# A change to a kernel

A Trainium2 kernel in Tile for eight cores. Each change is traced through the code before it is run; then its result is given, and at the end why.

## The inputs

From the reference program:

~~~python
D_MODEL = 1024
BATCH = 1
SEQ = 256
DEPTH = 2
EPS = 1e-6
GM_WIDTH = 512
GM_GROUPS = 4
GM_GROUP_DIM = GM_WIDTH // GM_GROUPS
GM_CHUNK = 128
SSM_INNER = 1024
SSM_HEAD_DIM = 64
SSM_HEADS = SSM_INNER // SSM_HEAD_DIM
SSM_GROUPS = 2
SSM_STATE = 128
SSM_CONV = 4
SSM_CONV_DIM = SSM_INNER + 2 * SSM_GROUPS * SSM_STATE
SSM_CHUNK = 128
DA_HEADS = 4
DA_HEAD_DIM = 64
DA_V_DIM = 2 * DA_HEAD_DIM
DA_QK_WIDTH = DA_HEADS * 2 * DA_HEAD_DIM
DA_WIDTH = DA_HEADS * DA_V_DIM
ROPE_DIM = DA_HEAD_DIM // 4
ROPE_THETA = 500000.0
Q_BLOCK = 128
N_BRANCH = 3
IN_SIZES = (GM_WIDTH, GM_WIDTH, SSM_INNER, SSM_CONV_DIM, SSM_HEADS, DA_QK_WIDTH, DA_QK_WIDTH, DA_WIDTH, N_BRANCH * D_MODEL)
IN_DIM = sum(IN_SIZES)
FFN_DIM = 2816
FFN_CONV = 3
kernel_name = 'hybrid_gmlp_ssd_diffattn_block'
~~~

The reference program's inputs, by name, type and shape, before any split over the cores:

~~~text
x: bfloat16 [1, 256, 1024]
attn_norm_g: bfloat16 [2, 1024]
w_in: bfloat16 [2, 1024, 8208]
gm_v_norm_g: bfloat16 [2, 512]
gm_w_s: bfloat16 [2, 4, 128, 128]
gm_b_s: bfloat16 [2, 4, 128]
ssm_conv_w: bfloat16 [2, 1536, 4]
ssm_conv_b: bfloat16 [2, 1536]
ssm_dt_bias: bfloat16 [2, 16]
ssm_a_log: bfloat16 [2, 16]
ssm_d: bfloat16 [2, 16]
ssm_norm_g: bfloat16 [2, 1024]
da_q_norm_g: bfloat16 [2, 64]
da_k_norm_g: bfloat16 [2, 64]
da_lambda: bfloat16 [2, 4, 64]
da_subln_g: bfloat16 [2, 128]
w_branch_a: bfloat16 [2, 512, 1024]
w_branch_b: bfloat16 [2, 1024, 1024]
w_branch_c: bfloat16 [2, 512, 1024]
w_out: bfloat16 [2, 1024, 1024]
ffn_norm_g: bfloat16 [2, 1024]
ffn_w_up: bfloat16 [2, 1024, 5632]
ffn_conv_w: bfloat16 [2, 5632, 3]
ffn_conv_b: bfloat16 [2, 5632]
ffn_w_down: bfloat16 [2, 2816, 1024]
~~~

## The kernel

This version passes the check below. Parts that the changes do not touch are left out, as marked.

~~~python
import contextlib
import math
import numpy as np
import ml_dtypes
import concourse.bass as bass
from concourse import mybir
AF = mybir.ActivationFunctionType
ALU = mybir.AluOpType
BF = mybir.dt.bfloat16
F32 = mybir.dt.float32
EPS = 1e-6
L = 2
GROUPS = [list(range(8))]
GC = 0.7978845608028654
def input_shard_spec():
    return {}
def _consts():
    U = np.triu(np.ones((128, 128), np.float32))
    ident = np.eye(128, dtype=np.float32)
# ... lines 20 to 22 left out
    cos, sin = np.cos(ang).astype(np.float32), np.sin(ang).astype(np.float32)
    tab = np.concatenate([cos, cos, -sin, sin], axis=1).reshape(2, 128, 32).transpose(1, 0, 2).reshape(128, 64)
    return np.concatenate([ident, U], axis=1).astype(ml_dtypes.bfloat16), np.ascontiguousarray(tab, dtype=np.float32)
def kernel(tc, ins, outs):
    nc = tc.nc
    ins = {k: v[tuple(slice(None) for _ in v.shape)] for k, v in ins.items()}
    V, S, G, T = nc.vector, nc.scalar, nc.gpsimd, nc.tensor
    X = mybir.AxisListType.X
    cb_np, cf_np = _consts()
    cb_d = nc.inline_tensor(cb_np, name="cbf")
    cf_d = nc.inline_tensor(cf_np, name="cf32")
    pid = nc.sync.partition_id()
    with contextlib.ExitStack() as es:
# ... lines 36 to 38 left out
        pr_ = es.enter_context(tc.psum_pool(name="psr", bufs=1))
        def ps(shape, dt=F32):
            return pp.tile(shape, dt, name="p", tag="p")
        def sb(shape, dt, name, bufs=1):
            return wk.tile(shape, dt, name=name, tag=name, bufs=bufs)
        def P(shape, dt, name, tag=None):
            return pool.tile(shape, dt, name=name, tag=tag) if tag else pool.tile(shape, dt, name=name)
        def bcast(src):
            return src.partition_broadcast(128)
        sd = nc.sync.dma_start
        x_in = ins["x"]
        xt = P([128, 2, 1024], BF, "xt", "big1")
        for c in range(2):
            sd(out=xt[:, c, :], in_=x_in[0, 128 * c:128 * c + 128, :])
        cbt = P([128, 1024], BF, "cbt")
        nc.scalar.dma_start(out=cbt[:, 0:256], in_=cb_d[:, :])
# ... lines 55 to 73 stand in the diff
        def win_tiles(l):
            return dict(wdt=P([128, 8, 2], BF, f"wdt{l}"), wt=P([128, 8, 512], BF, f"wt{l}"),
                        wx=P([128, 8, 384], BF, f"wx{l}", "wx"), wz=P([128, 8, 128], BF, f"wz{l}", "wz"),
                        wg=P([128, 8, 384], BF, f"wg{l}", "wg"))
        def load_win(l, W, params):
            w = ins["w_in"][l].rearrange("(k p) c -> p k c", p=128)
            def d(o, off, n, pieces):
                st = 8 // pieces
                for i in range(pieces):
                    sd(out=o[:, st * i:st * i + st], in_=w[:, st * i:st * i + st, bass.ds(off, n)])
            big, small = (1, 1) if l == 0 else (4, 2)
            hd = (pid // 2) * 128
            wt, wx, wg = W["wt"], W["wx"], W["wg"]
            grp = pid // 4
            par = []
            if params:
                cbv = ins["ssm_conv_b"]
                offs = (pid * 128, grp * 128 + 1024, grp * 128 + 1280)
# ... lines 92 to 109 stand in the diff
                for _ in range(n):
# ... lines 111 to 136 stand in the diff
            wac = P([128, 8, 128], BF, f"wac{l}")
            wb = P([128, 8, 128], BF, f"wb{l}")
            wo = P([128, 1024], BF, f"wo{l}")
            cs = bass.ds(pid * 128, 128)
            for i in range(4):
                k2 = slice(2 * i, 2 * i + 2)
                sd(out=wb[:, k2], in_=ins["w_branch_b"][l].rearrange("(k p) c -> p k c", p=128)[:, k2, cs])
            for i in range(2):
                k4 = slice(4 * i, 4 * i + 4)
                sd(out=wac[0:64, k4], in_=ins["w_branch_a"][l].rearrange("(k p) c -> p k c", p=64)[:, k4, cs])
                sd(out=wac[64:128, k4], in_=ins["w_branch_c"][l].rearrange("(k p) c -> p k c", p=64)[:, k4, cs])
            for i in range(2):
                sd(out=wo[:, 512 * i:512 * i + 512], in_=ins["w_out"][l, cs, 512 * i:512 * i + 512])
# ... lines 150 to 167 left out
        sd(out=x32[:], in_=x_in[0, bass.ds(pid * 32, 32), :])
# ... lines 169 to 181 left out
        NS = 12
        hT = [P([128, 8, 256], BF, f"hT{l}") for l in range(L)]
        b = dict(
                st=P([128, 8, 2], F32, "stR"),
                oa=P([128, 8, 256], BF, "oaR"),
# ... lines 187 to 194 left out
        bufs = [b] * L
# ... lines 196 to 200 left out
        cc = es.enter_context(tc.collective(replica_groups=GROUPS, shared_outs=shared, sems=NS * L))
        es.enter_context(tc.manual_schedule(engines={E.PE, E.Activation, E.DVE, E.Pool}))
        def gather(dst, src, sem, pat="R P F -> S P R F"):
            inc = cc.remote_dma_broadcast_einops(dst, src, remote_sem=sem, repeat=pat)
            return lambda: cc.wait_inc(sem, inc, acquire=[dst])
        def a2a(dst, src, sem):
            inc = cc.remote_dma_broadcast_einops(dst, src, remote_sem=sem, rearrange="R P S F -> S P R F")
            return lambda: cc.wait_inc(sem, inc, acquire=[dst])
# ... lines 209 to 212 left out
        onesrow = P([1, 256], BF, "onesrow")
# ... lines 214 to 221 left out
        G.memset(cbt[:, 384:512], 0.0)
        G.memset(cbt[:, 768:1024], 0.0)
        def act_rsqrt(out, in_, n, shape, name):
            t = sb(shape, F32, "rl_" + name)
            S.activation(t[:], in_, AF.Ln, bias=epst[:, 0:1], scale=1.0 / n)
            S.activation(out, t[:], AF.Exp, scale=-0.5)
        def pool_rsqrt(out, ss, eps):
            G.tensor_scalar(out=ss[:], in0=ss[:], scalar1=eps, scalar2=None, op0=ALU.add)
            G.tensor_tensor(out=out[:], in0=ss[:], in1=mhalf[:], op=ALU.pow)
        def warm(n):
            if n == 0:
                return
            p = ps([128, 512])
            for _ in range(n):
# ... lines 236 to 244 stand in the diff
        S.activation(junk[:, 0, :], xt[:, 0, :], AF.Square, accum_out=ss0[:, 0:1])
        V.scalar_tensor_tensor(out=junk[:, 1, :], in0=xt[:, 1, :], scalar=1.0, in1=xt[:, 1, :], op0=ALU.mult, op1=ALU.mult, accum_out=ss0[:, 1:2])
        act_rsqrt(rs0[:], ss0[:], 1024, [128, 2], "x")
# ... lines 248 to 257 stand in the diff
                for c in range(2):
                    T.matmul(p[:, i, 128 * c:128 * c + 128], lhsT=xt[:, c, 128 * (2 * q + i):128 * (2 * q + i) + 128], rhs=dgx[:, c, :], start=True, stop=True)
            for i in range(2):
                k = 2 * q + i
                if k in (0, 2, 4, 6):
                    S.activation(hT[0][:, k, :], p[:, i, :], AF.Copy, scale=attn_g[:, 0, k:k + 1])
                else:
                    V.tensor_scalar(out=hT[0][:, k, :], in0=p[:, i, :], scalar1=attn_g[:, 0, k:k + 1], scalar2=None, op0=ALU.mult)
        lam_init = [0.8 - 0.6 * math.exp(-0.3 * l) for l in range(L)]
        ropeA = P([128, L, 2, 4, 64], BF, "ropeA")
# ... lines 268 to 315 stand in the diff
            V.tensor_copy(dtbf[:].rearrange("p l h -> p (l h)"), p[:, 0:4])
            S.activation(aneg[:].rearrange("p l h -> p (l h)"), p[:, 4:8], AF.Exp)
            V.tensor_scalar(out=aneg[:], in0=aneg[:], scalar1=-1.0, scalar2=None, op0=ALU.mult)
        def setup_misc():
            p = ps([128, 256])
            T.matmul(p[:], lhsT=onesrow[0:1, 0:128], rhs=prw[0:1, 256:512], start=True, stop=True)
            V.tensor_scalar(out=vgh[:].rearrange("p l c -> p (l c)"), in0=p[:, 0:128], scalar1=0.5 * math.sqrt(512.0), scalar2=None, op0=ALU.mult)
            for l in range(L):
                V.tensor_scalar(out=sgf[:, l], in0=p[:, 128 + 64 * l:192 + 64 * l], scalar1=(1.0 - lam_init[l]) * math.sqrt(128.0), scalar2=None, op0=ALU.mult)
            lamv = prw[0:1, 512:1024].rearrange("o (l v c) -> o l v c", l=L, v=4)
            t1 = sb([1, L, 2, 64], F32, "lm1")
            V.tensor_tensor(out=t1[:], in0=lamv[:, :, 0::2, :], in1=lamv[:, :, 1::2, :], op=ALU.mult)
            t2 = sb([1, L, 2], F32, "lm2")
            V.tensor_reduce(out=t2[:], in_=t1[:], axis=X, op=ALU.add)
            t3 = sb([1, L, 2], F32, "lm3")
            S.activation(t3[:], t2[:], AF.Exp)
            t4 = sb([1, L], F32, "lm4")
            for l in range(L):
                V.scalar_tensor_tensor(out=t4[:, l:l + 1], in0=t3[:, l, 1:2], scalar=-lam_init[l], in1=t3[:, l, 0:1], op0=ALU.add, op1=ALU.subtract)
            q = ps([128, L])
            T.matmul(q[:], lhsT=onesf[:], rhs=t4[:], start=True, stop=True)
            V.tensor_copy(nlam[:], q[:])
# ... lines 338 to 341 left out
        def sum_norm_send(bufs2, waits, rscale, xc, gcol, dst, sem, fill, xname):
# ... lines 343 to 363 left out
            w = gather(dst[:], hs[:], sem, "R P k t -> S P k (R t)")
            warm(fill[1])
            return x1, w
        def evac(dst, q, p):
            o = dst[:, :, 2 * (q % 2):2 * (q % 2) + 2, :].rearrange("p s k t -> p k s t")
            i_ = p[:].rearrange("p k (s t) -> p k s t", s=8)
            if q % 2 == 0:
                S.copy(o, i_)
            else:
                V.tensor_copy(o, i_)
        def layer(l, xc, wait_h, hooks, late_setup):
            sems = cc.sems[NS * l:NS * l + NS]
            B = bufs[l]
            W = win[l]
            wdt, wt, wx, wz, wg = (W[n] for n in ("wdt", "wt", "wx", "wz", "wg"))
            wac, wb, wo = br[l]
            wup, wd = ff[l]
# ... lines 381 to 451 stand in the diff
                xp[i] = ps([128, 256])
                for k in range(8):
                    T.matmul(xp[i][:], lhsT=wx[:, k, 128 * i:128 * i + 128], rhs=h[:, k, :], start=(k == 0), stop=(k == 7))
            xs = [sb([128, 256], BF, f"xs{i}") for i in range(3)]
# ... lines 456 to 491 stand in the diff
                for m in range(2):
                    T.matmul(psc[m][:, csl[c]], lhsT=ident, rhs=negm if c == 0 else znegm, start=True, stop=False)
# ... lines 494 to 506 stand in the diff
                    V.tensor_reduce(out=nmx[:, c, m:m + 1], in_=psc[m][:, csl[c]], axis=X, op=ALU.max, negate=True)
            Pm = [sb([128, 2, 128], BF, "P0"), sb([128, 2, 256], BF, "P1")]
            sm = sb([128, 2, 2], F32, "sm")
            def pexp(c, m):
# ... lines 511 to 546 stand in the diff
                V.reciprocal(rsm[:, c, :], sm[:, c, :])
                V.tensor_scalar(out=dg[:, 2 * c, :], in0=ident, scalar1=rsm[:, c, 0:1], scalar2=None, op0=ALU.mult)
                V.tensor_scalar(out=dg[:, 2 * c + 1, :], in0=ident, scalar1=rsm[:, c, 1:2], scalar2=nlam[:, l:l + 1], op0=ALU.mult, op1=ALU.mult)
# ... lines 550 to 596 stand in the diff
            rsv = sb([128, 2], F32, "rsv")
# ... lines 598 to 605 stand in the diff
            S.copy(prev[:].rearrange("p h d -> p (h d)"), pst[:])
            py = ps([128, 256])
            for hh in range(2):
                o = py[64 * hh:64 * hh + 64, :]
                tp = (0, 64 * hh)
# ... lines 611 to 629 stand in the diff
            gate(1)
            psy = ps([128, 2])
            for c in range(2):
                T.matmul(psy[:, c:c + 1], lhsT=ysq[:, 128 * c:128 * c + 128], rhs=ones[:, 0:1], start=True, stop=True)
# ... lines 634 to 647 stand in the diff
            gate_tanh(2)
            hooks[2]()
            w_yz()
            Pb = ps([128, 256])
            for k in range(8):
                T.matmul(Pb[:], lhsT=wb[:, k, :], rhs=B["yz"][:, k, :], start=(k == 0), stop=(k == 7))
            w_sy()
            sty = sb([128, 2], F32, "sty")
            V.tensor_reduce(out=sty[:], in_=B["sy"][:].rearrange("p r c -> p c r"), axis=X, op=ALU.add)
# ... lines 657 to 666 left out
                    T.matmul(p[:], lhsT=wac[r, k, :], rhs=B["oa"][r, k, :], start=(k == 0), stop=(k == 7), tile_position=(64 * i, 0))
# ... lines 668 to 685 left out
            for q in range(4):
                evac(mS[q // 2], q, pw[q])
                if q % 2 == 1:
                    wm[q // 2] = a2a(B[f"m{q // 2}"][:], mS[q // 2][:].rearrange("p s k t -> p s (k t)"), sems[4 + q // 2])
            S.preload_act_table_set("natural_log_exp_and_others")
            warm(8)
            x1, w_h2 = sum_norm_send((B["m0"], B["m1"]), wm, 0.5, xc, ffn_g[:, l], B["h2"], sems[6], (2, 10), "x1")
            S.preload_act_table_set("silu_and_others")
            if l == 1:
# ... lines 695 to 701 left out
                w_xo = a2a(xoR[:], xo[:], sems[9])
# ... lines 703 to 724 left out
            if l == 0:
# ... lines 726 to 731 left out
                for q in range(4):
                    evac(rS[q // 2], q, pd[q])
                    if q % 2 == 1:
                        wr[q // 2] = a2a(B[f"rs{q // 2}"][:], rS[q // 2][:].rearrange("p s k t -> p s (k t)"), sems[7 + q // 2])
                S.preload_act_table_set("natural_log_exp_and_others")
                warm(8)
                return sum_norm_send((B["rs0"], B["rs1"]), wr, 1.0, x1, attn_g[:, 1], hT[1], sems[9], (2, 10), "x2")
# ... lines 739 to 744 left out
            for c in range(2):
# ... lines 746 to 748 left out
                wr[c] = a2a(B[f"rs{c}"][:], rS[:], sems[7 + c])
            w_xo()
            wo_ = []
            for c in range(2):
# ... lines 753 to 756 left out
                for r in range(8):
                    T.matmul(pf[:], lhsT=ident, rhs=B[f"rs{c}"][:, r, :], start=False, stop=(r == 7))
                of = sb([128, 128], BF, f"of{c}")
                if c == 0:
                    S.copy(of[:], pf[:])
                else:
                    V.tensor_copy(of[:], pf[:])
                wo_.append(gather(outR[c][:], of[:], sems[10 + c], "R P F -> S P (R F)"))
# ... lines 765 to 780 stand in the diff
            for k in range(8):
                T.transpose(pxr[:, k, :], x32[:, 128 * k:128 * k + 128], ident[0:32, 0:32])
            V.tensor_copy(xres[:], pxr[:])
            setup_gw(1)
        def late(l):
            for src, dst in ((fcw, fcwf), (fcb, fcbf)):
                V.tensor_copy(dst[:, l, :, 0:2], src[:, l, :, 0:2])
                V.tensor_copy(dst[0:96, l, :, 2], src[0:96, l, :, 2])
            if l == 0:
                setup_conv(1)
# ... lines 791 to 798 stand in the diff
        load_fconv(1)
        ff[1] = load_ffn(1)
        layer(1, x2, w_h, (nop, nop, nop), lambda: late(1))
~~~

## The check

Each version is built for the chip and then run in the instruction-level simulator with its race detector on. The run must end, and the outputs must be finite and agree with the reference within bounds. A version can fail by a data race, a semaphore race, a deadlock, NaN or inf, wrong values, a read of memory that it has not written, or a refusal by the build. The simulator fills memory that was never written with NaN and refuses most reads of bytes that still belong to an earlier tile. Tile gives a tile its slot at its first write; tiles of one tag take their slots in the order in which the code first writes them, while other ready work may be reordered; a deadlock over slots is found when the kernel is built. The race detector takes semaphore waits and drains, with what follows from them, as order. Queue order serves between TensorE's matmuls and transposes, except in the row-tile case below; on another engine it does not order a compute instruction's write after an earlier compute instruction's read, whatever the distance. It also counts as data races, when nothing orders them, two engines on one PSUM bank and 32-partition quadrant, reads included; two matmuls from different row tiles of one tiling mode into one bank and quadrant; and two Pool instructions in which different Q7 cores both read or both write the same 16 partitions, the cores being counted from each operand's start partition. A wait on an engine's compute instruction covers its earlier compute instructions. Most reads of SBUF or PSUM bytes last written under another tensor's name are refused, padding included.

## Change 1, to the kernel above

~~~diff
--- before.py
+++ after.py
@@ -55,19 +55,15 @@
         ident, Ub, ones = (cbt[:, 128 * i:128 * i + 128] for i in range(3))
         negm, znegm, negL = cbt[:, 512:640], cbt[:, 384:640], cbt[:, 640:768]
         Zid = cbt[0:32, 768:992]
-        pida = nc.scalar.partition_id()
-        rows = P([36, 128], BF, "rows")
+        rows = P([32, 128], BF, "rows")
         nc.scalar.dma_start(out=rows[0:16, :], in_=ins["attn_norm_g"].rearrange("l (k c) -> (l k) c", c=128))
         nc.scalar.dma_start(out=rows[16:32, :], in_=ins["ffn_norm_g"].rearrange("l (k c) -> (l k) c", c=128))
-        nc.scalar.dma_start(out=rows[32:34, :], in_=ins["ssm_norm_g"][:, bass.ds(pida * 128, 128)])
-        nc.scalar.dma_start(out=rows[34:36, :], in_=ins["gm_b_s"][:, bass.ds(pida // 2, 1), :].rearrange("l o t -> (l o) t"))
+        rows2 = P([6, 128], BF, "rows2")
         tabt = P([128, 64], F32, "tabt")
-        nc.scalar.dma_start(out=tabt[:], in_=cf_d[:, :])
         tab = tabt[:].rearrange("p (c s j) -> p c s j", c=2, s=2)
-        Uf = P([128, 128], F32, "Uf")
         prw = P([1, 1036], BF, "prw")
         cw = P([128, 3, L, 4], BF, "cw")
-        brow = P([1, L, 3, 128], BF, "brow")
+        brow = P([1, L, 2, 128], BF, "brow")
         gws = P([128, L, 128], BF, "gws")
         def row(a, n, src):
             sd(out=prw[0:1, a:a + n].rearrange("o (l c) -> o l c", l=L), in_=src.partition_broadcast(1))
@@ -92,18 +88,21 @@
                 par = [
                     lambda: row(0, 128, ins["da_q_norm_g"]),
                     lambda: row(128, 128, ins["da_k_norm_g"]),
+                    lambda: sd(out=cw[:, 1], in_=ins["ssm_conv_w"][:, bass.ds(offs[1], 128), :].rearrange("l c k -> c l k")),
+                    lambda: sd(out=tabt[:], in_=cf_d[:, :]),
+                    lambda: sd(out=cw[:, 2], in_=ins["ssm_conv_w"][:, bass.ds(offs[2], 128), :].rearrange("l c k -> c l k")),
+                    lambda: sd(out=cw[:, 0], in_=ins["ssm_conv_w"][:, bass.ds(offs[0], 128), :].rearrange("l c k -> c l k")),
                     lambda: row(1024, 4, ins["ssm_dt_bias"][:, bass.ds(pid * 2, 2)]),
                     lambda: row(1028, 4, ins["ssm_a_log"][:, bass.ds(pid * 2, 2)]),
-                    lambda: sd(out=cw[:, 1], in_=ins["ssm_conv_w"][:, bass.ds(offs[1], 128), :].rearrange("l c k -> c l k")),
-                    lambda: sd(out=cw[:, 2], in_=ins["ssm_conv_w"][:, bass.ds(offs[2], 128), :].rearrange("l c k -> c l k")),
-                    lambda: sd(out=cw[:, 0], in_=ins["ssm_conv_w"][:, bass.ds(offs[0], 128), :].rearrange("l c k -> c l k")),
-                    lambda: sd(out=brow[:, :, 1], in_=cbv[:, bass.ds(offs[1], 128)].partition_broadcast(1)),
-                    lambda: sd(out=brow[:, :, 2], in_=cbv[:, bass.ds(offs[2], 128)].partition_broadcast(1)),
-                    lambda: sd(out=brow[:, :, 0], in_=cbv[:, bass.ds(offs[0], 128)].partition_broadcast(1)),
+                    lambda: sd(out=prw[0:1, 512:1024].rearrange("o (l v c) -> o l v c", l=L, v=4), in_=ins["da_lambda"].partition_broadcast(1)),
                     lambda: row(256, 128, ins["gm_v_norm_g"][:, bass.ds(pid * 64, 64)]),
+                    lambda: row(384, 128, ins["da_subln_g"][:, bass.ds((pid % 2) * 64, 64)]),
                     lambda: row(1032, 4, ins["ssm_d"][:, bass.ds(pid * 2, 2)]),
-                    lambda: row(384, 128, ins["da_subln_g"][:, bass.ds((pid % 2) * 64, 64)]),
-                    lambda: sd(out=prw[0:1, 512:1024].rearrange("o (l v c) -> o l v c", l=L, v=4), in_=ins["da_lambda"].partition_broadcast(1)),
+                    lambda: sd(out=rows2[0:2, :], in_=ins["ssm_norm_g"][:, bass.ds(pid * 128, 128)]),
+                    lambda: sd(out=rows2[2:4, :], in_=ins["gm_b_s"][:, bass.ds(pid // 2, 1), :].rearrange("l o t -> (l o) t")),
+                    lambda: sd(out=rows2[4:6, :], in_=cbv[:, bass.ds(offs[0], 128)]),
+                    lambda: sd(out=brow[:, :, 0], in_=cbv[:, bass.ds(offs[1], 128)].partition_broadcast(1)),
+                    lambda: sd(out=brow[:, :, 1], in_=cbv[:, bass.ds(offs[2], 128)].partition_broadcast(1)),
                     lambda: sd(out=gws[:], in_=ins["gm_w_s"][:, bass.ds(pid // 2, 1), :, :].rearrange("l o t s -> t (l o) s")),
                 ]
             def p(n=1):
@@ -111,26 +110,25 @@
                     if par:
                         par.pop(0)()
             d(wt[:, :, 0:128], hd + 3600, 128, big)
-            p()
+            p(3)
             d(wt[:, :, 128:256], hd + 4112, 128, big)
-            p()
+            p(3)
+            d(W["wdt"][:], pid * 2 + 3584, 2, 1)
+            p(1)
             d(wt[:, :, 256:320], hd + 4624 + 64 - (pid % 2) * 64, 64, small)
+            p(2)
             d(wt[:, :, 320:384], pid * 64 + 4624, 64, small)
-            p()
+            p(2)
             d(wt[:, :, 384:448], pid * 64 + 512, 64, small)
-            p()
+            p(2)
             d(wt[:, :, 448:512], pid * 64, 64, small)
-            p()
-            d(W["wdt"][:], pid * 2 + 3584, 2, 1)
-            p()
-            d(wx[:, :, 128:256], grp * 128 + 3072, 128, big)
-            p(2)
-            d(wx[:, :, 256:384], grp * 128 + 3328, 128, big)
             p(2)
             d(wx[:, :, 0:128], pid * 128 + 2048, 128, big)
             p(2)
+            d(wx[:, :, 128:256], grp * 128 + 3072, 128, big)
+            p(9)
+            d(wx[:, :, 256:384], grp * 128 + 3328, 128, big)
             d(W["wz"][:], pid * 128 + 1024, 128, big)
-            p(9)
             for i in range(3):
                 d(wg[:, :, 128 * i:128 * i + 128], pid * 128 + (5136 + 1024 * i), 128, big)
         def load_branch(l):
@@ -236,9 +234,9 @@
                 T.matmul(p[:], lhsT=ident, rhs=cbt[:, 0:512], start=True, stop=True)
         S.preload_act_table_set("natural_log_exp_and_others")
         warm(6)
-        pcol = ps([128, 36], BF)
-        T.transpose(pcol[:], rows[:], ident[0:36, 0:36])
-        cols = P([128, 36], F32, "cols")
+        pcol = ps([128, 32], BF)
+        T.transpose(pcol[:], rows[:], ident[0:32, 0:32])
+        cols = P([128, 32], F32, "cols")
         ss0 = P([128, 2], F32, "ss0")
         rs0 = P([128, 2], F32, "rs0")
         junk = sb([128, 2, 1024], BF, "junk")
@@ -248,10 +246,10 @@
         warm(4)
         attn_g = cols[:, 0:16].rearrange("p (l k) -> p l k", l=L)
         ffn_g = cols[:, 16:32].rearrange("p (l k) -> p l k", l=L)
+        V.tensor_copy(cols[:], pcol[:])
         dgx = P([128, 2, 128], BF, "dgx")
         for c in range(2):
             V.tensor_scalar(out=dgx[:, c, :], in0=ident, scalar1=rs0[:, c:c + 1], scalar2=None, op0=ALU.mult)
-        V.tensor_copy(cols[:], pcol[:])
         for q in range(4):
             p = ps([128, 2, 256])
             for i in range(2):
@@ -268,48 +266,51 @@
         ropeB = P([128, L, 2, 4, 16], F32, "ropeB")
         identf = P([128, 128], F32, "identf")
         def setup_rope(l):
-            for q in range(2):
-                A = sb([128, 64], F32, f"rA{q}")
-                G.tensor_scalar(out=A[:], in0=pbs[:, 128 * q + 64 * l:128 * q + 64 * l + 64], scalar1=0.125 if q == 0 else 1.0, scalar2=None, op0=ALU.mult)
-                for c in range(2):
-                    rA, rB = ropeA[:, l, c, 2 * q:2 * q + 2, :], ropeB[:, l, c, 2 * q:2 * q + 2, :]
-                    cos, sin = tab[:, c, 0, :], tab[:, c, 1, :]
-                    bc = lambda a, n: a.unsqueeze(1).to_broadcast([128, 2, n])
-                    G.tensor_copy(rA[:, :, 16:64], bc(A[:, 16:64], 48))
-                    G.tensor_tensor(out=rA[:, :, 0:16], in0=bc(A[:, 0:16], 16), in1=bc(cos, 16), op=ALU.mult)
-                    G.tensor_tensor(out=rB[:, :, 0:8], in0=bc(A[:, 8:16], 8), in1=bc(sin[:, 0:8], 8), op=ALU.mult)
-                    G.tensor_tensor(out=rB[:, :, 8:16], in0=bc(A[:, 0:8], 8), in1=bc(sin[:, 8:16], 8), op=ALU.mult)
+            A = sb([128, 2, 64], F32, "rA")
+            G.tensor_copy(A[:], pbs[:].rearrange("p (q l d) -> p l q d", q=2, l=L)[:, l])
+            for c in range(2):
+                rA = ropeA[:, l, c].rearrange("p (q m) d -> p q m d", q=2)
+                rB = ropeB[:, l, c].rearrange("p (q m) d -> p q m d", q=2)
+                cos, sin = tab[:, c, 0, :], tab[:, c, 1, :]
+                bA = lambda a, b: A[:, :, a:b].unsqueeze(2).to_broadcast([128, 2, 2, b - a])
+                bT = lambda t, n: t.unsqueeze(1).unsqueeze(1).to_broadcast([128, 2, 2, n])
+                G.tensor_copy(rA[:, :, :, 16:64], bA(16, 64))
+                G.tensor_tensor(out=rA[:, :, :, 0:16], in0=bA(0, 16), in1=bT(cos, 16), op=ALU.mult)
+                G.tensor_tensor(out=rB[:, :, :, 0:8], in0=bA(8, 16), in1=bT(sin[:, 0:8], 8), op=ALU.mult)
+                G.tensor_tensor(out=rB[:, :, :, 8:16], in0=bA(0, 8), in1=bT(sin[:, 8:16], 8), op=ALU.mult)
         pbs = P([128, 256], F32, "pbs")
         ppr = ps([128, 256])
         T.matmul(ppr[:], lhsT=onesrow[0:1, 0:128], rhs=prw[0:1, 0:256], start=True, stop=True)
-        V.tensor_copy(pbs[:], ppr[:])
+        V.tensor_scalar(out=pbs[:, 0:128], in0=ppr[:, 0:128], scalar1=0.125, scalar2=None, op0=ALU.mult)
+        V.tensor_copy(pbs[:, 128:256], ppr[:, 128:256])
         cwf = P([128, 3, L, 4], F32, "cwf")
-        V.tensor_scalar(out=cwf[:], in0=cw[:], scalar1=0.5, scalar2=None, op0=ALU.mult)
-        V.tensor_copy(Uf[:], Ub)
-        V.tensor_scalar(out=negL, in0=Ub, scalar1=1e30, scalar2=-1e30, op0=ALU.mult, op1=ALU.add)
-        V.tensor_tensor(out=negm, in0=ident, in1=Ub, op=ALU.subtract)
-        V.tensor_scalar(out=negm, in0=negm, scalar1=1e30, scalar2=None, op0=ALU.mult)
         G.tensor_scalar(out=identf[:], in0=ident, scalar1=32.0, scalar2=None, op0=ALU.mult)
         setup_rope(0)
         G.tensor_copy(cbt[0:32, 864:896], ident[0:32, 0:32])
-        browh = P([1, L, 3, 128], BF, "browh")
+        browh = P([1, L, 2, 128], BF, "browh")
         dtbf = P([128, L, 2], F32, "dtbf")
         aneg = P([128, L, 2], F32, "aneg")
         vgh = P([128, L, 64], F32, "vgh")
         gbh = P([128, L], F32, "gbh")
+        cbh = P([128, L], F32, "cbh")
         dcol = P([128, L], F32, "dcol")
-        sngf = cols[:, 32:34]
+        cols2 = P([128, 6], F32, "cols2")
+        sngf = cols2[:, 0:2]
         sgf = P([128, L, 64], F32, "sgf")
-        diag = P([128, L, 3, 4, 128], BF, "diag")
+        diag = P([128, L, 2, 4, 128], BF, "diag")
         nlam = P([128, L], F32, "nlam")
         gwT = P([128, L, 128], BF, "gwT")
         fcwf = P([128, L, 2, 3, 3], F32, "fcwf")
         fcbf = P([128, L, 2, 3], F32, "fcbf")
         xres = P([128, 8, 32], F32, "xres")
+        def setup_masks():
+            V.tensor_scalar(out=negL, in0=Ub, scalar1=1e30, scalar2=-1e30, op0=ALU.mult, op1=ALU.add)
+            V.tensor_tensor(out=negm, in0=ident, in1=Ub, op=ALU.subtract)
+            V.tensor_scalar(out=negm, in0=negm, scalar1=1e30, scalar2=None, op0=ALU.mult)
         def setup_conv(l):
-            for i in (1, 2, 0):
+            for i in (1, 2):
                 for k in range(4):
-                    V.tensor_scalar(out=diag[:, l, i, k, :], in0=ident, scalar1=cwf[:, i, l, k:k + 1], scalar2=None, op0=ALU.mult)
+                    V.tensor_scalar(out=diag[:, l, i - 1, k, :], in0=ident, scalar1=cwf[:, i, l, k:k + 1], scalar2=None, op0=ALU.mult)
         def setup_dt():
             p = ps([128, 8])
             T.matmul(p[:], lhsT=onesrow[0:1, 0:128], rhs=prw[0:1, 1024:1032], start=True, stop=True)
@@ -381,71 +382,63 @@
             h = hT[l]
             if wait_h:
                 wait_h()
-            ptm, qk, qrs, qm, qb = ([None, None] for _ in range(5))
+            ptA, ptB, qk, qm, qb = ([None, None] for _ in range(5))
             qr = sb([128, 2, 2, 128], BF, "qr")
             vg = sb([128, 2, 256], BF, "vg")
             va, gin = vg[:, :, 0:128], vg[:, :, 128:256]
-            def tm(c):
-                ptm[c] = ps([128, 512])
+            def tm(dst, c, sl):
+                dst[c] = ps([128, 256])
                 for k in range(8):
-                    T.matmul(ptm[c][:], lhsT=h[:, k, 128 * c:128 * c + 128], rhs=wt[:, k, :], start=(k == 0), stop=(k == 7))
-            def qk_stat(c):
+                    T.matmul(dst[c][:], lhsT=h[:, k, 128 * c:128 * c + 128], rhs=wt[:, k, sl], start=(k == 0), stop=(k == 7))
+            qsq = [sb([128, 4, 64], BF, f"qsq{c}") for c in range(2)]
+            qss = sb([128, 8], F32, "qss")
+            qrs = sb([128, 8], F32, "qrs")
+            for c in range(2):
+                tm(ptA, c, slice(0, 256))
+                S.activation(qsq[c][:], ptA[c][:].rearrange("p (g d) -> p g d", g=4), AF.Square)
                 qk[c] = sb([128, 4, 64], BF, f"qk{c}")
-                S.copy(qk[c][:], ptm[c][:, 0:256].rearrange("p (g d) -> p g d", g=4))
-                qsq = sb([128, 4, 64], BF, f"qsq{c}")
-                V.tensor_tensor(out=qsq[:], in0=qk[c][:], in1=qk[c][:], op=ALU.mult)
-                qss = sb([128, 4], F32, f"qss{c}")
-                V.tensor_reduce(out=qss[:], in_=qsq[:], axis=X, op=ALU.add)
-                qrs[c] = sb([128, 4], F32, f"qrs{c}")
-                act_rsqrt(qrs[c][:], qss[:], 64, [128, 4], f"q{c}")
-            def vu_copy(c):
-                S.copy(vg[:, c, :], ptm[c][:, 256:512])
-            def rope_b(c):
-                rB = ropeB[:, l, c]
+                S.copy(qk[c][:], ptA[c][:].rearrange("p (g d) -> p g d", g=4))
                 qb[c] = sb([128, 4, 16], F32, f"qb{c}")
-                V.tensor_tensor(out=qb[c][:, :, 0:8], in0=qk[c][:, :, 8:16], in1=rB[:, :, 0:8], op=ALU.mult)
-                V.tensor_tensor(out=qb[c][:, :, 8:16], in0=qk[c][:, :, 0:8], in1=rB[:, :, 8:16], op=ALU.mult)
-            def rope_a(c):
                 qm[c] = sb([128, 4, 64], BF, f"qm{c}")
-                V.tensor_tensor(out=qm[c][:], in0=qk[c][:], in1=ropeA[:, l, c], op=ALU.mult)
-            def rope_add(c):
-                V.tensor_tensor(out=qm[c][:, :, 0:16], in0=qm[c][:, :, 0:16], in1=qb[c][:], op=ALU.add)
-            def rope_out(c):
-                V.tensor_tensor(out=qr[:, c].rearrange("p q (m d) -> p (q m) d", m=2), in0=qm[c][:], in1=qrs[c][:].unsqueeze(2).to_broadcast([128, 4, 64]), op=ALU.mult)
-            tm(0)
             pdt = ps([128, 2, 2])
             for c in range(2):
                 for k in range(8):
                     T.matmul(pdt[:, c, :], lhsT=h[:, k, 128 * c:128 * c + 128], rhs=wdt[:, k, :], start=(k == 0), stop=(k == 7))
-            tm(1)
-            qk_stat(0)
-            vu_copy(0)
+            for c in range(2):
+                tm(ptB, c, slice(256, 512))
+            for c in range(2):
+                V.tensor_reduce(out=qss[:, 4 * c:4 * c + 4], in_=qsq[c][:], axis=X, op=ALU.add)
+                G.tensor_tensor(out=qb[c][:, :, 0:8], in0=qk[c][:, :, 8:16], in1=ropeB[:, l, c, :, 0:8], op=ALU.mult)
+                G.tensor_tensor(out=qb[c][:, :, 8:16], in0=qk[c][:, :, 0:8], in1=ropeB[:, l, c, :, 8:16], op=ALU.mult)
+                if c == 0:
+                    V.tensor_tensor(out=qm[c][:], in0=qk[c][:], in1=ropeA[:, l, c], op=ALU.mult)
+            act_rsqrt(qrs[:], qss[:], 64, [128, 8], "q")
             dtr = sb([128, 2, 2], F32, "dtr")
             V.tensor_tensor(out=dtr[:], in0=pdt[:], in1=dtbf[:, l, :].unsqueeze(1).to_broadcast([128, 2, 2]), op=ALU.add)
+            V.tensor_tensor(out=qm[1][:], in0=qk[1][:], in1=ropeA[:, l, 1], op=ALU.mult)
             d4 = dtr[:].rearrange("p c h -> p (c h)")
             nab = sb([128, 4], F32, "nab")
-            rope_b(0)
             V.scalar_tensor_tensor(out=nab[:], in0=d4, scalar=-1.0, in1=d4, op0=ALU.mult, op1=ALU.min)
             S.activation(nab[:], nab[:], AF.Exp)
             S.activation(nab[:], nab[:], AF.Ln, bias=1.0)
-            rope_a(0)
+            S.copy(vg[:, 0, :], ptB[0][:])
+            S.preload_act_table_set("exp_and_others")
+            for c in range(2):
+                V.tensor_tensor(out=qm[c][:, :, 0:16], in0=qm[c][:, :, 0:16], in1=qb[c][:], op=ALU.add)
+            for c in range(2):
+                V.tensor_tensor(out=qr[:, c].rearrange("p q (m d) -> p (q m) d", m=2), in0=qm[c][:], in1=qrs[:, 4 * c:4 * c + 4].unsqueeze(2).to_broadcast([128, 4, 64]), op=ALU.mult)
             dt = sb([128, 4], F32, "dt")
             V.scalar_tensor_tensor(out=dt[:], in0=d4, scalar=0.0, in1=nab[:], op0=ALU.max, op1=ALU.add)
-            rope_add(0)
             dta = sb([128, 4], F32, "dta")
             V.tensor_tensor(out=dta[:].rearrange("p (c h) -> p c h", c=2), in0=dt[:].rearrange("p (c h) -> p c h", c=2), in1=aneg[:, l, :].unsqueeze(1).to_broadcast([128, 2, 2]), op=ALU.mult)
-            rope_out(0)
-            qk_stat(1)
-            vu_copy(1)
-            S.preload_act_table_set("exp_and_others")
-            rope_b(1)
-            rope_a(1)
-            rope_add(1)
-            rope_out(1)
-            gq = sb([128, 2, 128], F32, "gq")
-            G.tensor_tensor(out=gq[:], in0=gin, in1=gin, op=ALU.mult)
-            G.tensor_scalar(out=gq[:], in0=gq[:], scalar1=GC * 0.044715, scalar2=GC, op0=ALU.mult, op1=ALU.add)
-            G.tensor_tensor(out=gq[:], in0=gq[:], in1=gin, op=ALU.mult)
+            dhl = sb([128, 2, 4], BF, "dhl")
+            V.tensor_copy(dhl[:, 0, :], dta[:])
+            V.tensor_tensor(out=dhl[:, 1, :], in0=dta[:], in1=dhl[:, 0, :], op=ALU.subtract)
+            hooks[0]()
+            pqt = ps([128, 2, 2, 128], BF)
+            for c in range(2):
+                for q in range(2):
+                    T.transpose(pqt[:, q, c, :], qr[:, c, q, :], ident)
             xbc = [sb([128, 256], BF, f"xbc{i}") for i in range(3)]
             xp = [None] * 3
             def xproj(i):
@@ -456,36 +449,23 @@
             pcv, th = [None] * 3, [None] * 3
             def conv(i):
                 p = pcv[i] = ps([128, 256])
-                T.matmul(p[:], lhsT=browh[:, l, i, :], rhs=onesrow[:], start=True, stop=False)
+                T.matmul(p[:], lhsT=browh[:, l, i - 1, :], rhs=onesrow[:], start=True, stop=False)
                 for j in range(4):
                     sh = 3 - j
-                    T.matmul(p[:, sh:256], lhsT=diag[:, l, i, j, :], rhs=xbc[i][:, 0:256 - sh], start=False, stop=(j == 3))
+                    T.matmul(p[:, sh:256], lhsT=diag[:, l, i - 1, j, :], rhs=xbc[i][:, 0:256 - sh], start=False, stop=(j == 3))
             def conv_tanh(i):
                 th[i] = sb([128, 256], BF, f"th{i}")
                 S.activation(th[i][:], pcv[i][:], AF.Tanh)
             def conv_out(i):
                 V.scalar_tensor_tensor(out=xs[i][:], in0=th[i][:], scalar=1.0, in1=pcv[i][:], op0=ALU.add, op1=ALU.mult)
-            xproj(1)
-            pac = ps([128, 4])
-            T.matmul(pac[:], lhsT=Uf[:], rhs=dta[:], start=True, stop=True)
-            prow = pr_.tile([128, 4, 128], F32, name="prow", tag="prow")
-            for i in range(4):
-                T.matmul(prow[:, i, :], lhsT=dta[:, i:i + 1].to_broadcast([128, 128]), rhs=Uf[:], start=(i == 0), stop=True, skip_group_check=True)
-            V.tensor_copy(xbc[1][:], xp[1][:])
-            nacs = sb([128, 4], F32, "nacs")
-            V.tensor_scalar(out=nacs[:], in0=pac[:], scalar1=-1.0, scalar2=None, op0=ALU.mult)
-            hooks[0]()
-            xproj(2)
-            pqt = ps([128, 2, 2, 128], BF)
-            for c in range(2):
-                for q in range(2):
-                    T.transpose(pqt[:, q, c, :], qr[:, c, q, :], ident)
-            V.tensor_copy(xbc[2][:], xp[2][:])
+            xproj(0)
+            S.copy(vg[:, 1, :], ptB[1][:])
             qT = sb([128, 2, 256], BF, "qT")
             S.copy(qT[:], pqt[:].rearrange("p q c t -> p q (c t)"))
-            conv(1)
-            erow = sb([128, 2, 128], BF, "erow")
-            S.activation(erow[:], prow[:, 2:4, :], AF.Exp)
+            gq = sb([128, 2, 128], F32, "gq")
+            G.tensor_tensor(out=gq[:], in0=gin, in1=gin, op=ALU.mult)
+            G.tensor_scalar(out=gq[:], in0=gq[:], scalar1=GC * 0.044715, scalar2=GC, op0=ALU.mult, op1=ALU.add)
+            G.tensor_tensor(out=gq[:], in0=gq[:], in1=gin, op=ALU.mult)
             psc = [ps([128, 384]), ps([128, 384])]
             csl = [slice(0, 128), slice(128, 384)]
             for c in range(2):
@@ -494,13 +474,16 @@
                 for m in range(2):
                     r = slice(64 * m, 64 * m + 64)
                     T.matmul(psc[m][:, csl[c]], lhsT=qT[r, 0, 128 * c:128 * c + 128], rhs=qT[r, 1, 0:128 * c + 128], start=False, stop=True, tile_position=(64 * m, 0))
-            conv_tanh(1)
-            conv_out(1)
-            S.activation(gq[:], gq[:], AF.Tanh)
-            conv(2)
-            for i in range(4):
-                T.matmul(prow[:, i, :], lhsT=ident, rhs=negL, start=False, stop=True, skip_group_check=True)
-            xproj(0)
+            S.copy(xbc[0][:], xp[0][:])
+            xproj(1)
+            xproj(2)
+            cx = sb([128, 256], F32, "cx")
+            pcv[0] = cx
+            wk4 = lambda j: cwf[:, 0, l, j:j + 1]
+            G.tensor_scalar(out=cx[:], in0=xbc[0][:], scalar1=wk4(3), scalar2=cbh[:, l:l + 1], op0=ALU.mult, op1=ALU.add)
+            for j in range(3):
+                sh = 3 - j
+                G.scalar_tensor_tensor(out=cx[:, sh:256], in0=xbc[0][:, 0:256 - sh], scalar=wk4(j), in1=cx[:, sh:256], op0=ALU.mult, op1=ALU.add)
             nmx = sb([128, 2, 2], F32, "nmx")
             for c in range(2):
                 for m in range(2):
@@ -511,36 +494,26 @@
                 S.activation(Pm[c][:, m, :], psc[m][:, csl[c]], AF.Exp, bias=nmx[:, c, m:m + 1], accum_out=sm[:, c, m:m + 1])
             pexp(0, 0)
             pexp(0, 1)
-            conv_tanh(2)
+            S.activation(gq[:], gq[:], AF.Tanh)
             pexp(1, 0)
             pexp(1, 1)
             uv = sb([128, 2, 128], F32, "uv")
             V.scalar_tensor_tensor(out=uv[:], in0=gq[:], scalar=1.0, in1=gin, op0=ALU.add, op1=ALU.mult)
+            S.copy(xbc[1][:], xp[1][:])
             ssv = sb([128, 2], F32, "ssv", bufs=2)
             jv = sb([128, 64], F32, "jv")
             for c in range(2):
                 S.activation(jv[:], uv[:, c, 0:64], AF.Square, accum_out=ssv[:, c:c + 1])
             w_st = gather(B["st"][:], ssv[:], sems[0])
-            conv_out(2)
-            V.tensor_copy(xbc[0][:], xp[0][:])
-            pcb = ps([128, 2, 128])
-            for c in range(2):
-                T.matmul(pcb[:, c, :], lhsT=xs[1][:, 128 * c:128 * c + 128], rhs=xs[2][:, 128 * c:128 * c + 128], start=True, stop=True)
-            pxt = ps([128, 3, 128], BF)
-            T.transpose(pxt[:, 2, :], xs[1][:, 0:128], ident)
-            hooks[1]()
-            conv(0)
-            dec = sb([128, 4, 128], BF, "dec")
-            def decay(i):
-                S.activation(dec[:, i, :], prow[:, i, :], AF.Exp, bias=nacs[:, i:i + 1])
-            decay(0)
-            decay(1)
-            conv_tanh(0)
+            pac = ps([128, 4])
+            for i in range(2):
+                T.matmul(pac[:], lhsT=Ub, rhs=dhl[:, i, :], start=(i == 0), stop=(i == 1))
+            prow = pr_.tile([128, 4, 128], F32, name="prow", tag="prow")
+            for i in range(4):
+                for e in range(2):
+                    T.matmul(prow[:, i, :], lhsT=dhl[:, e, i:i + 1].to_broadcast([128, 128]), rhs=Ub, start=(i == 0 and e == 0), stop=(e == 1), skip_group_check=True)
             rsm = sb([128, 2, 2], F32, "rsm")
             dg = sb([128, 4, 128], BF, "dg")
-            pz = ps([128, 256])
-            for k in range(8):
-                T.matmul(pz[:], lhsT=wz[:, k, :], rhs=h[:, k, :], start=(k == 0), stop=(k == 7))
             ppt = ps([128, 3, 128])
             blocks = [[(0, 0)], [(1, 0), (2, 1)]]
             def pnorm(c):
@@ -550,47 +523,37 @@
                 for i, kb in blocks[c]:
                     for m in range(2):
                         T.matmul(ppt[:, i, :], lhsT=Pm[c][:, m, 128 * kb:128 * kb + 128], rhs=dg[:, 2 * c + m, :], start=(m == 0), stop=(m == 1))
+            S.copy(xbc[2][:], xp[2][:])
+            conv(1)
             pnorm(0)
             pnorm(1)
-            Ch = sb([128, 2, 128], BF, "Ch")
-            V.tensor_tensor(out=Ch[:], in0=erow[:], in1=xs[2][:, 128:256].unsqueeze(1).to_broadcast([128, 2, 128]), op=ALU.mult)
-            conv_out(0)
+            nacs = sb([128, 4], F32, "nacs")
+            V.tensor_scalar(out=nacs[:], in0=pac[:], scalar1=-1.0, scalar2=None, op0=ALU.mult)
+            erow = sb([128, 2, 128], BF, "erow")
+            S.activation(erow[:], prow[:, 2:4, :], AF.Exp)
+            conv_tanh(1)
+            conv_out(1)
+            for i in range(4):
+                T.matmul(prow[:, i, :], lhsT=ident, rhs=negL, start=False, stop=True, skip_group_check=True)
+            conv(2)
             PT = sb([128, 3, 128], BF, "PT")
             S.copy(PT[:], ppt[:])
-            decay(2)
-            decay(3)
-            for c in range(2):
-                T.transpose(pxt[:, c, :], xs[0][:, 128 * c:128 * c + 128], ident)
             po = ps([128, 2, 128])
             T.matmul(po[:, 0, :], lhsT=PT[:, 0, :], rhs=va[:, 0, :], start=True, stop=True)
             T.matmul(po[:, 1, :], lhsT=PT[:, 1, :], rhs=va[:, 0, :], start=True, stop=False)
             T.matmul(po[:, 1, :], lhsT=PT[:, 2, :], rhs=va[:, 1, :], start=False, stop=True)
-            MT = sb([128, 4, 128], BF, "MT")
-            def mt(c):
-                V.tensor_tensor(out=MT[:, 2 * c:2 * c + 2, :], in0=dec[:, 2 * c:2 * c + 2, :], in1=pcb[:, c, :].unsqueeze(1).to_broadcast([128, 2, 128]), op=ALU.mult)
-            mt(0)
-            xdt = sb([128, 4, 64], BF, "xdt")
-            V.tensor_tensor(out=xdt[:], in0=pxt[:, 0:2, :].rearrange("p c (h d) -> p (c h) d", h=2), in1=dt[:].unsqueeze(2).to_broadcast([128, 4, 64]), op=ALU.mult)
-            xde = sb([128, 2, 64], BF, "xde")
-            V.tensor_tensor(out=xde[:], in0=xdt[:, 0:2, :], in1=dec[:, 0:2, 127:128].to_broadcast([128, 2, 64]), op=ALU.mult)
-            btok = sb([128, 128], BF, "btok")
-            S.copy(btok[:], pxt[:, 2, :])
-            mt(1)
+            conv_tanh(0)
+            conv_out(0)
+            conv_tanh(2)
+            conv_out(2)
+            hooks[1]()
+            dec = sb([128, 4, 128], BF, "dec")
+            def decay(i):
+                S.activation(dec[:, i, :], prow[:, i, :], AF.Exp, bias=nacs[:, i:i + 1])
             sso = sb([128, 2], F32, "sso")
             jo = sb([128, 128], F32, "jo")
             for c in range(2):
                 S.activation(jo[:], po[:, c, :], AF.Square, accum_out=sso[:, c:c + 1])
-            tz = sb([128, 256], BF, "tz")
-            S.activation(tz[:], pz[:], AF.Tanh, scale=0.5)
-            tg = sb([128, 3, 256], BF, "tg")
-            pg = [None] * 3
-            def gate(i):
-                pg[i] = ps([128, 256])
-                for k in range(8):
-                    T.matmul(pg[i][:], lhsT=wg[:, k, 128 * i:128 * i + 128], rhs=h[:, k, :], start=(k == 0), stop=(k == 7))
-            def gate_tanh(i):
-                S.activation(tg[:, i, :], pg[i][:], AF.Tanh, scale=0.5)
-            gate(0)
             w_st()
             sst = sb([128, 2], F32, "sst")
             V.tensor_reduce(out=sst[:], in_=B["st"][:].rearrange("p r c -> p c r"), axis=X, op=ALU.add)
@@ -598,8 +561,33 @@
             pool_rsqrt(rsv, sst, 4 * 512 * EPS)
             rso = sb([128, 2], F32, "rso")
             pool_rsqrt(rso, sso, 128 * EPS)
-            zs = sb([128, 256], BF, "zs")
-            V.scalar_tensor_tensor(out=zs[:], in0=tz[:], scalar=1.0, in1=pz[:], op0=ALU.add, op1=ALU.mult)
+            decay(0)
+            decay(1)
+            pcb = ps([128, 2, 128])
+            for c in range(2):
+                T.matmul(pcb[:, c, :], lhsT=xs[1][:, 128 * c:128 * c + 128], rhs=xs[2][:, 128 * c:128 * c + 128], start=True, stop=True)
+            pxt = ps([128, 3, 128], BF)
+            T.transpose(pxt[:, 2, :], xs[1][:, 0:128], ident)
+            for c in range(2):
+                T.transpose(pxt[:, c, :], xs[0][:, 128 * c:128 * c + 128], ident)
+            btok = sb([128, 128], BF, "btok")
+            S.copy(btok[:], pxt[:, 2, :])
+            decay(2)
+            decay(3)
+            xdt = sb([128, 4, 64], BF, "xdt")
+            V.tensor_tensor(out=xdt[:], in0=pxt[:, 0:2, :].rearrange("p c (h d) -> p (c h) d", h=2), in1=dt[:].unsqueeze(2).to_broadcast([128, 4, 64]), op=ALU.mult)
+            MT = sb([128, 4, 128], BF, "MT")
+            def mt(c):
+                V.tensor_tensor(out=MT[:, 2 * c:2 * c + 2, :], in0=dec[:, 2 * c:2 * c + 2, :], in1=pcb[:, c, :].unsqueeze(1).to_broadcast([128, 2, 128]), op=ALU.mult)
+            xde = sb([128, 2, 64], BF, "xde")
+            V.tensor_tensor(out=xde[:], in0=xdt[:, 0:2, :], in1=dec[:, 0:2, 127:128].to_broadcast([128, 2, 64]), op=ALU.mult)
+            mt(0)
+            Ch = sb([128, 2, 128], BF, "Ch")
+            V.tensor_tensor(out=Ch[:], in0=erow[:], in1=xs[2][:, 128:256].unsqueeze(1).to_broadcast([128, 2, 128]), op=ALU.mult)
+            mt(1)
+            pz = ps([128, 256])
+            for k in range(8):
+                T.matmul(pz[:], lhsT=wz[:, k, :], rhs=h[:, k, :], start=(k == 0), stop=(k == 7))
             pst = ps([128, 128])
             T.matmul(pst[:], lhsT=btok[:], rhs=xde[:].rearrange("p h d -> p (h d)"), start=True, stop=True)
             prev = sb([128, 2, 64], BF, "prev")
@@ -611,19 +599,40 @@
                 T.matmul(o[:, 0:128], lhsT=xdt[:, hh, :], rhs=MT[:, hh, :], start=True, stop=True, tile_position=tp)
                 T.matmul(o[:, 128:256], lhsT=xdt[:, 2 + hh, :], rhs=MT[:, 2 + hh, :], start=True, stop=False, tile_position=tp)
                 T.matmul(o[:, 128:256], lhsT=prev[:, hh, :], rhs=Ch[:, hh, :], start=False, stop=True, tile_position=tp)
+            tz = sb([128, 256], BF, "tz")
+            S.activation(tz[:], pz[:], AF.Tanh, scale=0.5)
             vn = sb([128, 2, 64], BF, "vn")
             for c in range(2):
                 V.scalar_tensor_tensor(out=vn[:, c, :], in0=uv[:, c, 0:64], scalar=rsv[:, c:c + 1], in1=vgh[:, l, :], op0=ALU.mult, op1=ALU.mult)
             pm = ps([128, 2, 64])
             T.matmul(pm[:].rearrange("p c d -> p (c d)"), lhsT=gwT[:, l, :], rhs=vn[:].rearrange("p c d -> p (c d)"), start=True, stop=True)
+            yo = sb([128, 2, 128], BF, "yo")
+            for c in range(2):
+                V.scalar_tensor_tensor(out=yo[:, c, 64:128], in0=po[:, c, 64:128], scalar=rso[:, c:c + 1], in1=sgf[:, l, :], op0=ALU.mult, op1=ALU.mult)
+            V.scalar_tensor_tensor(out=yo[:, :, 0:64], in0=pm[:], scalar=gbh[:, l:l + 1], in1=uv[:, :, 64:128], op0=ALU.add, op1=ALU.mult)
+            pyo = ps([128, 2, 128], BF)
+            for c in range(2):
+                T.transpose(pyo[:, c, :], yo[:, c, :], ident)
+            oaS = sb([128, 256], BF, "oaS", bufs=2)
+            S.copy(oaS[:], pyo[:].rearrange("p c t -> p (c t)"))
+            w_oa = gather(B["oa"][:], oaS[:], sems[1])
+            tg = sb([128, 3, 256], BF, "tg")
+            pg = [None] * 3
+            def gate(i):
+                pg[i] = ps([128, 256])
+                for k in range(8):
+                    T.matmul(pg[i][:], lhsT=wg[:, k, 128 * i:128 * i + 128], rhs=h[:, k, :], start=(k == 0), stop=(k == 7))
+            def gate_tanh(i):
+                S.activation(tg[:, i, :], pg[i][:], AF.Tanh, scale=0.5)
+            gate(0)
+            zs = sb([128, 256], BF, "zs")
+            V.scalar_tensor_tensor(out=zs[:], in0=tz[:], scalar=1.0, in1=pz[:], op0=ALU.add, op1=ALU.mult)
             yt = sb([128, 256], F32, "yt")
             V.scalar_tensor_tensor(out=yt[:], in0=xs[0][:], scalar=dcol[:, l:l + 1], in1=py[:], op0=ALU.mult, op1=ALU.add)
-            yo = sb([128, 2, 128], BF, "yo")
-            V.scalar_tensor_tensor(out=yo[:, :, 0:64], in0=pm[:], scalar=gbh[:, l:l + 1], in1=uv[:, :, 64:128], op0=ALU.add, op1=ALU.mult)
+            yzg = sb([128, 256], BF, "yzg", bufs=2)
+            V.scalar_tensor_tensor(out=yzg[:], in0=yt[:], scalar=sngf[:, l:l + 1], in1=zs[:], op0=ALU.mult, op1=ALU.mult)
             yz = sb([128, 256], BF, "yz")
             V.tensor_tensor(out=yz[:], in0=yt[:], in1=zs[:], op=ALU.mult)
-            yzg = sb([128, 256], BF, "yzg", bufs=2)
-            V.scalar_tensor_tensor(out=yzg[:], in0=yt[:], scalar=sngf[:, l:l + 1], in1=zs[:], op0=ALU.mult, op1=ALU.mult)
             w_yz = gather(B["yz"][:], yzg[:], sems[2])
             ysq = sb([128, 256], BF, "ysq")
             S.activation(ysq[:], yz[:], AF.Square)
@@ -634,14 +643,6 @@
             ssy = sb([128, 2], F32, "ssy", bufs=2)
             S.copy(ssy[:], psy[:])
             w_sy = gather(B["sy"][:], ssy[:], sems[3])
-            for c in range(2):
-                V.scalar_tensor_tensor(out=yo[:, c, 64:128], in0=po[:, c, 64:128], scalar=rso[:, c:c + 1], in1=sgf[:, l, :], op0=ALU.mult, op1=ALU.mult)
-            pyo = ps([128, 2, 128], BF)
-            for c in range(2):
-                T.transpose(pyo[:, c, :], yo[:, c, :], ident)
-            oaS = sb([128, 256], BF, "oaS", bufs=2)
-            V.tensor_copy(oaS[:], pyo[:].rearrange("p c t -> p (c t)"))
-            w_oa = gather(B["oa"][:], oaS[:], sems[1])
             gate_tanh(0)
             gate_tanh(1)
             gate(2)
@@ -765,16 +766,22 @@
             for c in range(2):
                 wo_[c]()
                 sd(out=outs[0][0, 128 * c:128 * c + 128, :], in_=outR[c][:])
-        def hook_a0():
-            V.tensor_scalar(out=browh[:], in0=brow[:], scalar1=0.5, scalar2=None, op0=ALU.mult)
-        def hook_b0():
-            setup_misc()
-            V.tensor_scalar(out=gbh[:], in0=cols[:, 34:36], scalar1=0.5, scalar2=None, op0=ALU.mult)
+        def setup_cols():
+            pc = ps([128, 8], BF)
+            T.transpose(pc[:, 0:6], rows2[:], ident[0:6, 0:6])
+            V.tensor_copy(cols2[:], pc[:, 0:6])
+            V.tensor_scalar(out=gbh[:], in0=cols2[:, 2:4], scalar1=0.5, scalar2=None, op0=ALU.mult)
+            V.tensor_scalar(out=cbh[:], in0=cols2[:, 4:6], scalar1=0.5, scalar2=None, op0=ALU.mult)
             pdc = ps([128, L])
             dv = prw[0:1, 1032:1036].rearrange("o (l h) -> o l h", h=2)
             for hh in range(2):
                 T.matmul(pdc[:], lhsT=selr[0:1, hh, :], rhs=dv[:, :, hh], start=(hh == 0), stop=(hh == 1))
             V.tensor_copy(dcol[:], pdc[:])
+        def hook_a0():
+            setup_masks()
+            V.tensor_scalar(out=browh[:], in0=brow[:], scalar1=0.5, scalar2=None, op0=ALU.mult)
+            setup_conv(0)
+        def hook_b0():
             setup_gw(0)
         def mid0():
             pxr = ps([128, 8, 32], BF)
@@ -791,8 +798,9 @@
                 setup_rope(1)
         nop = lambda: None
         win[1] = win_tiles(1)
+        V.tensor_scalar(out=cwf[:], in0=cw[:], scalar1=0.5, scalar2=None, op0=ALU.mult)
         setup_dt()
-        setup_conv(0)
+        setup_misc()
         x2, w_h = layer(0, xres, None, (hook_a0, hook_b0, mid0), lambda: late(0))
         load_win(1, win[1], False)
         br[1] = load_branch(1)
~~~

### Trace

1. Hunks in order, what each alters.
- Loads: `rows` shrinks to [32,128]; `rows2` [6,128] is new; `Uf` goes; `brow` becomes [1,L,2,128].
- `par`: reordered, now carrying `tabt`, three `rows2` loads and a `brow` of two slots; the `p(n)` counts change.
- `pcol`/`cols` shrink to 32 columns; the `cols` copy moves ahead of `dgx`.
- `setup_rope` uses 4-D views and one `rA` buffer; 0.125 moves into `pbs`; `cwf` and the masks leave this place.
- New tiles `cbh`, `cols2`; `sngf = cols2[:, 0:2]`; `diag` and `browh` hold two streams; `setup_masks` is new.
- Layer front: `tm` splits into `ptA`/`ptB` of tag `p`; one `qrs`; `qb` on Pool; `dhl` as a bf16 high/low split.
- Stream 0's convolution moves to Pool in `cx`; `pac`/`prow` use `Ub` with `dhl`; the SSD part and `yo`/`oaS` (`sems[1]`) move.
- `setup_cols` is defined; `hook_a0` and `hook_b0` are rewritten; the tail runs `cwf`, `setup_dt()`, `setup_misc()`.

2. Do all parameter loads get issued? The new `par` list has 18 entries: two rows, `cw` 1, `tabt`, `cw` 2, `cw` 0, two rows (1024, 1028), `da_lambda`, rows 256, 384 and 1032, three `rows2`, two `brow`, `gws`. The pops are 3+3+1+2+2+2+2+2+9 = 26, so the list empties by `p(9)`. `rows2[0:6]` is covered by 0:2, 2:4, 4:6. Nothing stays unloaded.

3. `pcol`: `T.transpose(pcol[:], rows[:], ident[0:32, 0:32])` turns [32,128] into [128,32], an even bf16 count. The readers `attn_g` and `ffn_g` use columns 0:32 only, and `V.tensor_copy(cols[:], pcol[:])` precedes the `hT[0]` scaling. That move is sound. Former readers of columns 32 to 36 were `sngf` (32:34) and `gbh` (34:36); both now go through `cols2`.

4. Rope: `A` views `pbs` as (q, l, d), which matches the old offset 128q+64l. The 0.125 is applied once, on `pbs[:, 0:128]`. `ropeA[:, l, c]` splits its 4 rows as (q m), matching old `2*q:2*q+2`. Pool operands all start at partition 0 and are SBUF. Values agree.

5. Masks: `negm` and `negL` are now written by `setup_masks()` in `hook_a0`, that is at `hooks[0]()` of layer 0. The first reader of `negm` is the `psc` matmul after `pqt`, and of `negL` the later `prow` matmul. Both come after the hook. `browh` and `setup_conv(0)` are in the same hook, before `conv(1)`; `cwf` is written before the layer. Those bytes are ready.

6. Can the `p` slots lock up? Live tiles at the widest early points: `ptA`s, `pdt`, `ptB`s is five, with the `ptA` readers already coded; then `psc` two plus `xp[1]`, `xp[2]` is four; later `po`, `pz`, `py`, `pm` and neighbours. The pool's `bufs` stands in a line left out. Taking one bank for `prow`, at most seven remain, and each release comes from instructions coded before a need for an eighth tile. No cycle shows in the printed lines.

7. `prow` accumulation: only `i == 0 and e == 0` has `start=True`, which clears the bits of the bank for all quadrants. `prow[:, 1..3]` first writes find clear bits and overwrite, their `e=1` pass adds, and the `negL` pass adds again. The Trainium skill's PSUM page gives exactly this idiom for groups on disjoint columns. `erow` is read before `negL` is added, in code order.

8. Stream 0 on Pool: `G.tensor_scalar(out=cx[:], in0=xbc[0][:], scalar1=wk4(3), scalar2=cbh[:, l:l + 1], op0=ALU.mult, op1=ALU.add)`. `cx` and `xbc[0]` are SBUF, so Pool touches no PSUM. The taps j=0..2 with shifts 3,2,1 match the old matmuls; `scalar1` and `scalar2` are both F32. `conv_out(0)` reads `cx` as `pcv[0]`. The arithmetic is right provided `cbh` holds half the bias. Whether Pool accepts `scalar_tensor_tensor` the Trainium skill does not say.

9. Who writes `cbh`? The printed writer is `V.tensor_scalar(out=cbh[:], in0=cols2[:, 4:6], ...)`, inside `setup_cols`. Who calls `setup_cols`?
- `hook_a0`: `setup_masks()`, `browh`, `setup_conv(0)`.
- `hook_b0`: `setup_gw(0)`.
- `mid0`: `pxr`, `xres`, `setup_gw(1)`.
- `late`: the `fcwf`/`fcbf` copies, `setup_conv(1)`, `setup_rope(1)`.
- Tail: `cwf`, `setup_dt()`, `setup_misc()`, `layer(0, ...)`.
- `setup_misc`, to its last printed line: `vgh`, `sgf`, `nlam`.

None has the call.

10. Might an unseen line call it? The name is new in this diff, and the lines left out are the same in both versions; the old kernel has no `setup_cols`. Hunk totals also leave no gap: the hook hunk counts 3+11+4+2+2 = 22 lines, as its header says, and the tail hunk 9. Old `hook_b0` did its `gbh` and `dcol` work inline; those lines became the body of the uncalled function.

11. Consequence: `cols2`, `cbh`, `gbh` and `dcol` are allocated and never written. In layer 0 the readers are, in code order: Pool's `cx` with `cbh[:, 0:1]`, then `gbh[:, l:l + 1]` in `yo`, `dcol[:, l:l + 1]` in `yt`, `sngf[:, l:l + 1]` in `yzg`. The first is met on every schedule and every core. Since a tile gets its slot at its first write, `cbh` never gets one; a read of it is a read of memory nothing wrote. If it were read anyway it would be NaN through `cx`, `xs[0]` and the output.

12. Remaining places: `oaS` now goes out before `yzg`, on its own `sems[1]`. `w_st()` still precedes the read of `B["st"]`. `yo` columns 64:128 read `po`, `rso`, `sgf`, all written earlier. No earlier failure appears.

13. Ranking: the missing call to `setup_cols()` is certain on every schedule, and its first reader is the `cx` instruction with `scalar2=cbh[:, l:l + 1]`. Nothing else found fails before it. The expected failure is a read of never-written memory, with NaN as the lesser reading of the same fault and a build refusal of the Pool operation as a side risk.

Verdict before the run: it reads memory that it has not written, or goes out of bounds (chance of passing: 3 in 100).

### Result

The version was refused by the build.

~~~text
ValueError: I-523: Engine Pool is invalid for TensorScalarPtr instruction. Must be DVE. A scalar_tensor_tensor runs only on the Vector engine (DVE), and the compiler refuses the program. Use nc.vector.scalar_tensor_tensor
~~~

## Trying a fix

The message refuses a `scalar_tensor_tensor` on Pool and names the Vector engine as the only one that runs it. Step 8 left that point open. The change rewrote stream 0's convolution as one `G.tensor_scalar` and, for j = 0 to 2, three `G.scalar_tensor_tensor` lines; every other printed `scalar_tensor_tensor` is already on `V`. A repair has to supply the same multiply and add on a legal engine. Moving only the taps to `V` needs no scratch tile, while a Pool pair of multiply and add would. The first product and the bias stay on Pool. Behind the refusal stands the fault of steps 9 to 11: `setup_cols` is never called. `hook_a0` runs before `cx` reads `cbh`, so the call belongs there.

~~~diff
--- before.py
+++ after.py
@@ -484,5 +484,5 @@
             for j in range(3):
                 sh = 3 - j
-                G.scalar_tensor_tensor(out=cx[:, sh:256], in0=xbc[0][:, 0:256 - sh], scalar=wk4(j), in1=cx[:, sh:256], op0=ALU.mult, op1=ALU.add)
+                V.scalar_tensor_tensor(out=cx[:, sh:256], in0=xbc[0][:, 0:256 - sh], scalar=wk4(j), in1=cx[:, sh:256], op0=ALU.mult, op1=ALU.add)
             nmx = sb([128, 2, 2], F32, "nmx")
             for c in range(2):
@@ -782,4 +782,5 @@
             V.tensor_scalar(out=browh[:], in0=brow[:], scalar1=0.5, scalar2=None, op0=ALU.mult)
             setup_conv(0)
+            setup_cols()
         def hook_b0():
             setup_gw(0)
~~~

The three taps become Vector instructions on SBUF operands that start at partition 0, and Tile orders them after Pool's first product. `setup_cols()` writes `cols2`, `cbh`, `gbh` and `dcol` before layer 0 reads them. It adds two short `p` tiles while `ptB[1]` is still held, which should fit. The remaining risks are Pool's `tensor_scalar` with two pointer scalars, which falls under the same instruction name, and a slot deadlock from the unseen `bufs`. Chance of passing: 80 in 100.

The patched version passed the check.

The run confirms the two hunks together; neither was tested alone, and the patched version was not run on a chip. The patch cures the fault for the check. It gives up Pool for the three taps, which join Vector's queue. The forecast's "falls under the same instruction name" reads into the message: the run shows only that Pool's two-pointer `tensor_scalar` is accepted. `setup_cols()` could also follow `setup_misc()` in the tail.

## Why change 1 failed

The deciding rule comes from the message: a `scalar_tensor_tensor` runs only on the Vector engine. It concerns engine and operation, so operands in SBUF do not help, and the build applies it whatever the data would be. Before the change, stream 0's convolution was a chain of matmuls into PSUM, and every printed `scalar_tensor_tensor` stood on `V`.

On a chip. The build refuses this version, so no program exists and nothing reaches a chip.

The trace in hindsight. Step 8 checked memory and taps but left the engine question open, and step 13 called a refusal "a side risk". The printed code offered a warning: the printed lines of the kernel before the change put only `memset`, `tensor_copy`, `tensor_tensor` and `tensor_scalar` on `G`, while each `scalar_tensor_tensor` stands on `V`. That does not prove the rule, but it marked this as a kind of Pool instruction that the printed kernel had not used before.

Step 13 also ranked wrongly: here the refusal of the Pool operation came before any failure from the unwritten read, however certain that read is. Step 12's "No earlier failure appears" is false for the same reason.

The missing call of steps 9 to 11 is a real second fault in the printed code. The patched version mends it with `setup_cols()` in `hook_a0`. That the unwritten read would have been the next failure is likely, but no run had the call missing with the taps on `V`.

To carry over. When a change moves work to Pool, check each operation name against the engine as well as its operands' memory: per the message, `scalar_tensor_tensor` is for the Vector engine only. Rank a possible build refusal ahead of faults that need the program to run.
